# A change to a kernel

A Trainium2 kernel in raw Bass. Each change is traced through the code before it is run; then its result is given, and at the end why.

## The inputs

From the reference program:

~~~python
D_MODEL = 1024
BATCH = 1
SEQ = 256
DEPTH = 2
N_MIXERS = 2
N_META = 16
N_HEADS = 16
QK_NOPE_DIM = 64
QK_ROPE_DIM = 32
QK_HEAD_DIM = QK_NOPE_DIM + QK_ROPE_DIM
V_HEAD_DIM = 64
Q_LORA_RANK = 384
KV_LORA_RANK = 256
ROPE_THETA = 10000.0
Q_BLOCK = 128
POOL_WINDOWS = (2, 4, 8, 16)
N_POOL_GROUPS = len(POOL_WINDOWS)
POOL_GROUP_DIM = D_MODEL // N_POOL_GROUPS
D_FF = 2816
CONV_WIDTH = 3
NORM_EPS = 1e-6
N_MLA_LAYERS = len(range(0, DEPTH, N_MIXERS))
N_POOL_LAYERS = DEPTH - N_MLA_LAYERS
DEPTH_2 = 1
GLA_HEADS = 4
GLA_DK = 64
GLA_DV = 128
GLA_QK_DIM = GLA_HEADS * GLA_DK
GLA_V_DIM = GLA_HEADS * GLA_DV
GATE_RANK = 16
GATE_NORMALIZER = 16.0
CHUNK = 64
CONV_DIM = 512
IN_SPLITS = (GLA_QK_DIM, GLA_QK_DIM, GLA_V_DIM, GLA_V_DIM, GATE_RANK, CONV_DIM, CONV_DIM, CONV_DIM)
IN_DIM = sum(IN_SPLITS)
MIX_DIM = GLA_V_DIM + CONV_DIM
FFN_HIDDEN = int(math.ceil(8 * D_MODEL / 3 / 256) * 256)
PLE_DIM = 256
_drawn_inputs = setup_inputs
def setup_inputs(seed=0):
    out = dict(first_inputs(seed))
    for name, value in second_inputs(seed + 1).items():
        if name != "x":
            out[name + "_2"] = value
    return out
def setup_inputs(seed=0):
    import zlib
    import numpy as np
    out = dict(_drawn_inputs(seed))
    spreads = {}
    factors = {'ffn_conv_b': 4.541, 'b_gate_2': 7.221, 'gn_g_2': 7.096, 'ln2_g_2': 3.187, 'ln3_g_2': 8.0}
    for name, (base, spread) in spreads.items():
        noise = np.random.default_rng([zlib.crc32(name.encode()), seed]).standard_normal(out[name].shape)
        drawn = base * np.exp(spread * noise) if base else spread * noise
        out[name] = __import__('jax').numpy.asarray(drawn.astype(out[name].dtype))
    for name, factor in factors.items():
        out[name] = (out[name] * factor).astype(out[name].dtype)
    return out
~~~

## The kernel

This version passes the check below. Parts that the changes do not touch are left out, as marked.

~~~python
from contextlib import ExitStack
import numpy as np
import concourse.bass as bass
from concourse import mybir
F32 = mybir.dt.float32
F32R = mybir.dt.float32r
BF16 = mybir.dt.bfloat16
I32 = mybir.dt.int32
ALU = mybir.AluOpType
ACT = mybir.ActivationFunctionType
AX = mybir.AxisListType.X
BY_SQRT = ("a0", "cq", "ck", "a1", "post0", "f0", "fpost0", "post1", "f1", "fpost1", "out")
LOOPED = ("e", "fpost0", "fpost1")
P = 128
D = 1024
DC = D // P
META, SEQ = 16, 256
T1 = META + SEQ
HISTORY = 2
FF = 2816
FC = FF // P
NH, NOPE, ROPE, VD = 16, 64, 32, 64
# ... lines 23 to 25 left out
QT = [(0, 96), (96, 96), (192, 80)]
# ... lines 27 to 30 left out
WIN = sum(T1 - t0 for t0, _ in TT)
PTOFF = [0, T1, T1 + 176]
SCALE = float(NOPE + ROPE) ** -0.5
# ... lines 34 to 41 left out
SLOT = 24 * P
# ... lines 43 to 52 left out
PIECES = DC // 2
# ... lines 54 to 60 left out
SQUARES_IN_M = {"a0": T1, "f0": T1, "a1": T1, "f1": SEQ + HISTORY, "g": SEQ, "out": SEQ}
# ... lines 62 to 65 left out
    at = 0
# ... lines 67 to 89 left out
FIRST_UNIT, FIRST_BLOCK, UNITS, BLOCKS = {}, {}, [], []
for _name, _units, _tiles, _blocks, _eng in STREAM:
    FIRST_UNIT[_name], FIRST_BLOCK[_name] = len(UNITS), len(BLOCKS)
# ... lines 93 to 99 left out
        UNITS.append(dict(name=_name, u=_u, tiles=_tiles, first=len(BLOCKS) - _blocks, blocks=_blocks))
# ... lines 101 to 113 left out
    first = n
# ... lines 115 to 117 left out
def vector_cols(n):
    if not pool_share(n):
        return UNITS[n]["tiles"] * P
    return UNITS[n]["tiles"] * P // 3 if UNITS[n]["name"] == "uqn" else (3 * UNITS[n]["tiles"] // 4) * P
# ... lines 122 to 132 left out
    def step(self, name=None):
        self.n += 1
        if name is not None:
            self.marks[name] = (self.engine, self.n, self.label if self.i is not None else None)
        return self.sem, 1
    def now(self):
        return self.sem, self.n if self.i is None else self.i * self.stride + self.n
def program(nc, dram, marks, final):
    ctx = ExitStack()
    with ctx:
        def sb(name, shape, dt=F32, stack=None):
            return (stack or ctx).enter_context(nc.sbuf_tensor(name, shape, dt))
        def sem(name):
            return ctx.enter_context(nc.semaphore(name))
        step_sems = {e: sem(f"{e}_steps") for e in ("vector", "scalar", "pool", "tensor")}
        def done(name, i=None):
            engine, n, loop = marks.get(name, ("scalar", 1, None))
            stride = marks.get(("stride", engine, loop), 1)
            if final and name not in marks:
                raise KeyError(name)
            if isinstance(i, tuple):
                i, n = i[0], n - i[1] * stride
            return step_sems[engine], n if i is None else i * stride + n
        products = sem("products")
        high_parts, low_parts_v, low_parts_g = sem("high_parts"), sem("low_parts_v"), sem("low_parts_g")
        freed = {"v": sem("freed_v"), "a": sem("freed_a")}
        loaded = [sem("weights_loaded_0"), sem("weights_loaded_1")]
# ... lines 160 to 168 left out
        raw = [sb(f"raw{s}", [P, SLOT]) for s in range(2)]
        wh = [sb(f"w_high{s}", [P, SLOT], F32R) for s in range(2)]
        wl = [sb(f"w_low{s}", [P, SLOT], F32R) for s in range(2)]
# ... lines 172 to 176 left out
        uh = sb("u_high", [P, DC, T1], F32R)
        ul = sb("u_low", [P, DC, T1], F32R)
        acc = sb("acc", [P, 1, 3 * P])
        sq = sb("sq", [P, 2, T1])
# ... lines 181 to 192 left out
        p_products = sb("p_products", [P, DC, SEQ])
        mla = ExitStack()
        Q = sb("q_heads", [P, NH, T1], stack=mla)
# ... lines 196 to 242 left out
        bank = [ctx.enter_context(nc.psum_tensor(f"bank{b}", [P, 512], F32)) for b in range(8)]
        latent_sq = [sq[:, 0, 0:T1], sq[:, 1, 0:T1]] + [m[:, c, :] for c in (5, 6, 7)]
        def post1_square(c):
            return pool_sq[:, c, :]
# ... lines 247 to 259 stand in the diff
        p_raws = [by_blocks(p_raw)[:, :, half * DC // 2 * P:(half + 1) * DC // 2 * P] for half in range(2)]
        block = ctx.enter_context(nc.Block())
        def through(n):
            return UNITS[n]["first"] + UNITS[n]["blocks"]
        def first_pieces():
            w = UNITS[0]["tiles"] * P // PIECES
            return [slice(p * w, (p + 1) * w) for p in range(PIECES)]
        @block.sync
        def _(sp):
            sp.dma_start(par[:, 0:DC], dram["par"][:, 0:DC]).then_inc(gains_in, 16)
            for p, cols in enumerate(first_pieces()):
                sp.dma_start(h[:, 2 * p:2 * p + 2, :], dram["h0"][:, 2 * p:2 * p + 2, :]).then_inc(h_in[p], 16)
                sp.dma_start(first_weights[:, cols], dram["w_dq"][0, :, cols])\
                    .then_inc(loaded[0] if p == PIECES - 1 else pieces_in[p], 16)
            sp.dma_start(ident[:, :], dram["ident"]).then_inc(ident_in, 16)
            def slot_free(n, shared=True):
                sp.wait_ge(high_parts, n - 1)
                sp.wait_ge(low_parts_v, n - 1)
# ... lines 278 to 286 left out
            for name, units, tiles, _, _ in STREAM:
                n0, cols, src = FIRST_UNIT[name], tiles * P, dram["w_" + name]
                if units < 8:
                    for u in range(units):
# ... lines 291 to 295 left out
                        if n == 2:
                            sp.wait_ge(loaded[0], 16)
# ... lines 298 to 304 left out
                        sp.dma_start(dst, from_).then_inc(loaded[n % 2], 16)
# ... lines 306 to 318 left out
                else:
                    apart = 4 if pool_share(n0) != pool_share(n0 + 2) or not pool_share(n0 + 2) else 2 if not pool_share(n0 - 1) else 0
                    for u in range(apart):
                        slot_free(n0 + u, pool_share(n0 + u - 2))
                        sp.dma_start(raw[(n0 + u) % 2][:, 0:cols], src[u, :, :]).then_inc(loaded[(n0 + u) % 2], 16)
                    with sp.Fori(0, (units - apart) // 2) as i:
                        for k in range(apart, apart + 2):
                            n = 2 * i + (n0 + k)
                            slot_free(n, pool_share(n0 + k - 2))
                            sp.dma_start(raw[(n0 + k) % 2][:, 0:cols], src[2 * i + k, :, :])\
                                .then_inc(loaded[(n0 + k) % 2], 16)
# ... lines 330 to 347 left out
        def first_half(n):
            return vector_cols(n) // P // 2 * P
# ... lines 350 to 362 left out
        def _(pe):
            S = Steps("tensor", step_sems["tensor"], marks)
            def parts_ready(n, i=None):
                at = n + 1 if i is None else 2 * i + (n + 1)
                pe.wait_ge(high_parts, at)
                pe.wait_ge(low_parts_v, at)
                if pool_share(n):
                    pe.wait_ge(low_parts_g, at)
            def bank_free(b, i=None, stride=0):
                before = BLOCKS[b]["before"]
                if before is not None:
                    x = BLOCKS[before]
                    pe.wait_ge(freed[x["eng"]], x["freed"] if i is None else i * stride + x["freed"])
            def three(out, hi, lo, rhi, rlo, start, stop):
                nc.tensor.matmul(out, hi, rhi, start=start, stop=False)
                nc.tensor.matmul(out, hi, rlo, start=False, stop=False)
                return nc.tensor.matmul(out, lo, rhi, start=False, stop=stop)
            def weights(n, j):
                return wh[n % 2][:, j * P:(j + 1) * P], wl[n % 2][:, j * P:(j + 1) * P]
            def unit(n, T, xs, chunk_ready=None, middle=None, i=None, order=None, first_low=None, between={}):
                U = UNITS[n]
                nb, kc = U["blocks"], U["tiles"] // U["blocks"]
# ... lines 385 to 390 left out
                for at, k in enumerate(order or range(kc)):
# ... lines 392 to 396 left out
                    if first_low is not None and k * nb * P == first_half(n):
                        parts_ready(n)
                    if at in between:
                        between[at]()
                    out = [bank[BLOCKS[U["first"] + b]["bank"]][:, 0:T] for b in range(nb)]
                    if low_ready is not None:
                        for b in range(nb):
                            hi, lo = weights(n, k * nb + b)
                            nc.tensor.matmul(out[b], hi, xs[0][:, k, 0:T], start=at == 0, stop=False)
                            nc.tensor.matmul(out[b], lo, xs[0][:, k, 0:T], start=False, stop=False)
                        low_ready(k)
                    for b in range(nb):
                        hi, lo = weights(n, k * nb + b)
                        if low_ready is not None:
                            last = nc.tensor.matmul(out[b], hi, xs[1][:, k, 0:T], start=False, stop=at == kc - 1)
                        else:
# ... lines 413 to 419 stand in the diff
                for b in range(nb):
                    bank_free(U["first"] + b)
                for k in range(kc):
# ... lines 423 to 452 stand in the diff
                parts_ready(n)
                bank_free(b)
                for _ in range(times):
                    nc.tensor.matmul(bank[BLOCKS[b]["bank"]][:, 0:T1], whole(n)[:, 0:P], whole(n)[:, 0:T1], start=True, stop=True)
            def blocks_in_turn(n, T, operands, kc, first_low=None, first=0, middle=None, between={}):
                U = UNITS[n]
                if first_low is not None:
                    pe.wait_ge(*done(first_low))
                for b in range(U["blocks"]):
                    if b == first:
                        parts_ready(n)
                    if b in between:
                        between[b]()
                    bank_free(U["first"] + b)
                    for k in range(kc):
                        hi, lo = weights(n, k * U["blocks"] + b)
# ... lines 469 to 473 left out
                    last.then_inc(products, 1)
# ... lines 475 to 492 left out
            def chunk_sums(name, n, k):
                pe.wait_ge(*done(f"{name} sq {k}"))
# ... lines 495 to 516 left out
                    nc.tensor.matmul(bank[BLOCKS[b]["bank"]][:, 0:T1], wh[n % 2][:, at:at + P], wh[n % 2][:, at:at + T1],
                                     start=True, stop=True)
# ... lines 519 to 525 left out
                    nc.tensor.matmul(bank[BLOCKS[b]["bank"]][:, 0:P], ones[:, :], ones[:, :], start=True, stop=True)
# ... lines 527 to 530 left out
            def u_ready(name):
                def wait(c):
                    i, k = (c // 2, c % 2) if name == "e" and c < DC - 2 else (None, c)
                    pe.wait_ge(*done(f"{name} u high {k}", i))
                    pe.wait_ge(*done(f"{name} u low {k}", i))
                return wait
            def high_then_low(name):
                return (lambda c: pe.wait_ge(*done(f"{name} u high {c}")),
                        lambda c: pe.wait_ge(*done(f"{name} u low {c}")))
            def squares(a, n):
                return [acc[:, a, t0:t0 + w] for t0, w in token_tiles(n)]
            def p_block(b):
                if b == 0:
                    for k in range(2):
                        pe.wait_ge(*done(f"p weights low {k}"))
# ... lines 546 to 549 left out
                if b in (4, 6):
                    pe.wait_ge(freed["v"], BLOCKS[through(FIRST_UNIT["pool"]) - 5 + b // 2]["freed"])
                at = b % 2 * SEQ
                out = bank[EMBEDDING_BANKS[b // 2]][:, at:at + SEQ]
                for k in range(2):
                    half, at = b // 4, (k * DC // 2 + b % 4) * P
                    last = three(out, p_wh[half][:, at:at + P], p_wl[half][:, at:at + P], p_h[:, k, :], p_l[:, k, :], k == 0, k == 1)
                if b % 2 == 1:
                    last.then_inc(*S.step(f"p block {b // 2}"))
            def ffn_up(l, T, sums_name):
                n0 = FIRST_UNIT[f"up{l}"]
                us = (uh, ul)
# ... lines 562 to 568 stand in the diff
                unit(n0 + 1, T, us, second_unit_ready if l == 1 else u_ready("f0") if l == 0 else None, None if l == 2 else lambda: norm_rows(sums_name, token_rows(R_BANK, T)),
                     first_low=f"{sums_name} next low",
                     between={DC - 2: lambda: norm_rows(sums_name, token_rows(R_BANK, T))} if l == 2 else {})
                with pe.Fori(0, (FC - 2) // 2) as i:
                    for k in range(2):
# ... lines 574 to 605 left out
            for k in range(DC):
# ... lines 607 to 618 left out
                for b in range(3):
# ... lines 620 to 625 left out
                    if k == DC - 1:
                        last.then_inc(products, 1)
# ... lines 628 to 716 left out
            def out_chunks(chunks, u=0):
                n = FIRST_UNIT["wo"] + u
                for k in chunks:
# ... lines 720 to 728 left out
                    for b in range(2):
                        hi, lo = weights(n, k * 2 + b)
# ... lines 731 to 768 left out
            def pooled(c, tiles, low):
                half, at = c // 4, slice(c * 256, c * 256 + 256)
                for t in tiles:
                    t0, nt_ = QT[t]
# ... lines 773 to 776 left out
                    if half == 0:
                        last = nc.tensor.matmul(out, h[:, c, t0:t0 + nt_], pool_weights[:, at], start=c % 2 == 0, stop=c % 2 == 1)
                        if c == 3:
                            last.then_inc(products, 1)
# ... lines 781 to 786 left out
                    if c % 4 == 3:
                        last.then_inc(products, 1)
# ... lines 789 to 794 left out
            for c in range(DC):
                tiles = range(len(QT) - c // 4)
                if c < DC // 2:
                    pe.wait_ge(*done(f"a1 h {c}"))
                    pooled(c, tiles, False)
                    continue
                if c == DC // 2:
                    for i in range(2):
                        pe.wait_ge(*done(f"p products {i}"))
# ... lines 804 to 807 left out
            pe.wait_ge(*done(f"a1 acc {DC - 3}"))
# ... lines 809 to 811 left out
            for c in (DC - 2, DC - 1):
                pe.wait_ge(*done(f"a1 sq {c}"))
                last = tile_sums(c, m[:, c, :], c == DC - 1)
            last.then_inc(*S.step("a1 sums"))
# ... lines 816 to 819 left out
            for c in range(DC):
# ... lines 821 to 824 left out
                bank_free(b)
                for t, (t0, nt_) in enumerate(QT):
                    last = nc.tensor.matmul(bank[BLOCKS[b]["bank"]][:, t0:t0 + WIN_COLS[t]],
# ... lines 828 to 830 left out
                last.then_inc(products, 1)
            p_block(4)
            p_block(5)
            norm_sums("post1", f"post1 acc {DC - 3}", squares(0, T1), True, late=(DC - 2, DC - 1))
            p_block(6)
            norm_rows("post1", token_rows(R_BANK, T1))
            p_block(7)
# ... lines 838 to 845 stand in the diff
            keep_busy(FIRST_UNIT["gin_a"], 11)
            def level(l):
                if l == DIAGONAL:
                    pe.wait_ge(freed["v"], BLOCKS[FIRST_BLOCK["gin_k"] + 1]["freed"])
# ... lines 850 to 855 left out
                for pair in range(2):
                    for i in range(2):
                        if l == FAR and i:
                            continue
                        for half in range(2):
                            part = slice(64 * half, 64 * half + 64)
# ... lines 862 to 881 left out
            for v in range(2):
                n = FIRST_UNIT["gin_v"] + v
                parts_ready(n)
                for t in range(2):
# ... lines 886 to 893 left out
                    last.then_inc(products, 1)
# ... lines 895 to 952 left out
        def _(act):
            S = Steps("scalar", step_sems["scalar"], marks)
            def high(n, i=None, first=None, middle=None):
                cols, U = UNITS[n]["tiles"] * P, UNITS[n]
# ... lines 957 to 967 left out
            def whole_half(n, gain):
                act.wait_ge(loaded[n % 2], 16 * (n // 2 + 1))
                act.wait_ge(products, through(n - 2))
                width = UNITS[n]["blocks"] * P
                for k in range(DC // 2):
                    cs = slice(k * width, (k + 1) * width)
                    nc.scalar.activation(whole(n)[:, cs], raw[n % 2][:, cs], ACT.Copy, scale=pcol(gain, k))\
                        .then_inc(*((high_parts, 1) if k == DC // 2 - 1 else S.step()))
            def block_done(b, i=None, stride=0):
                act.wait_ge(products, b + 1 if i is None else i * stride + (b + 1))
            def square(name, c, src, T, sem_and_1, k=None, i=None):
                if name in SQUARES_IN_M:
                    nc.scalar.activation(m[:, c, 0:T], src, ACT.Square).then_inc(*sem_and_1)
                    return
                if i is not None and name != "e":
                    act.wait_ge(*done(f"{name} acc {k}", (i, 1)))
                elif i is not None:
                    pass
                elif c >= 2 and name in LOOPED:
                    act.wait_ge(*done(f"{name} acc {c % 2}", (DC - 4) // 2))
                elif c >= 2:
                    act.wait_ge(*done(f"{name} acc {c - 2}"))
                nc.scalar.activation(sq[:, (c if k is None else k) % 2, 0:T], src, ACT.Square).then_inc(*sem_and_1)
# ... lines 991 to 996 left out
            def u_high(name, c, T, t0, gain, k=None, i=None):
                label = c if k is None else k
                if i is not None:
                    act.wait_ge(*done(f"{name} acc {k}", (i, 1)))
                nc.scalar.activation(uh[:, c, 0:T], h[:, c, t0:t0 + T], ACT.Copy, scale=pcol(gain, c))\
                    .then_inc(*S.step(f"{name} u high {label}"))
                square(name, c, h[:, c, t0:t0 + T], T, S.step(f"{name} sq {label}"), k, i)
            def post(name, c, n, b, gain, k=None, i=None, stride=0):
# ... lines 1005 to 1008 left out
                nc.scalar.activation(m[:, c, 0:T], src, ACT.Copy, scale=pcol(gain, c)).then_inc(freed["a"], 1)
            def ffn_up(l, T, conv, skip=0):
                n0, b0 = FIRST_UNIT[f"up{l}"], FIRST_BLOCK[f"up{l}"]
                def x_high(turn_, j):
                    k, i = turn_
                    act.wait_ge(*done(f"x full {l} {k}", i))
                    nc.scalar.activation(xh[:, j, 0:T], xf[:, 0:T], ACT.Copy).then_inc(*S.step(f"x high {l} {k}"))
                def turn(j, place, before):
                    k, i = place
                    n = n0 + (j if i is None else 2 + int(k[1]))
                    U = UNITS[n]
                    def conv_parts():
                        if before is not None:
                            act.wait_ge(*done(f"x full {l} {k}", i))
                        for hf in range(2):
                            B = BLOCKS[U["first"] + hf]
                            act.wait_ge(freed["v"], B["freed"] if i is None else 4 * i + B["freed"])
                            nc.scalar.activation(cv[:, hf, 0:T], ur[:, hf, 2 + skip:2 + skip + T], ACT.Identity,
                                                 bias=pcol(f"cb{l}", hf * FC + j),
                                                 scale=pcol(f"cw{l}", (2 * 2 + hf) * FC + j))\
# ... lines 1029 to 1066 left out
                        pool_weights_in()
            def p_in_parts():
                act.wait_ge(p_weights_in, 16)
                for half in range(2):
                    nc.scalar.activation(by_blocks(p_wh[half]), p_raws[half], ACT.Copy).then_inc(*S.step(f"p weights high {half}"))
# ... lines 1072 to 1086 stand in the diff
                act.wait_ge(products, through(n - 2))
                for c in range(DC // 2):
                    cs = slice(c * 256, (c + 1) * 256)
                    nc.scalar.activation(pool_weights[:, cs], raw[n % 2][:, cs], ACT.Copy, scale=pcol("mix_pre1", c))\
                        .then_inc(*S.step())
                nc.scalar.activation(wh[n % 2][:, at:2 * at], raw[n % 2][:, at:2 * at], ACT.Copy).then_inc(high_parts, 1)
# ... lines 1093 to 1095 left out
            for p in range(PIECES):
                c = 2 * p
                act.wait_ge(h_in[p], 16)
                if p < PIECES - 1:
                    nc.scalar.activation(first_u[:, c, :], h[:, c, :], ACT.Copy, scale=pcol("mix_pre0", c))\
# ... lines 1101 to 1106 left out
            cols = first_pieces()[PIECES - 1]
            act.wait_ge(loaded[0], 16)
            nc.scalar.activation(wh[0][:, cols], first_weights[:, cols], ACT.Copy).then_inc(high_parts, 1)
# ... lines 1110 to 1114 left out
            def latent_squares(js):
                for j in js:
                    b = FIRST_BLOCK["dq"] + j
                    act.wait_ge(freed["v"], BLOCKS[b]["freed"])
                    nc.scalar.activation(latent_sq[j], m[:, j, :], ACT.Square).then_inc(*S.step(f"latent sq {j}"))
# ... lines 1120 to 1129 left out
            def uqn_high(i):
                if i == 0:
                    act.wait_ge(loaded[(n + 3) % 2], 16 * ((n + 3) // 2 + 1))
                    act.wait_ge(products, through(n + 1))
                to, of = (some_blocks(t[(n + 3) % 2], *UQN_PARTS[i]) for t in (wh, raw))
                nc.scalar.activation(to, of, ACT.Copy).then_inc(*(S.step(f"uqn high {i}") if i < 3 else (high_parts, 1)))
# ... lines 1136 to 1140 left out
            nc.scalar.activation(mask_b[:, :], cmask[:, :], ACT.Copy).then_inc(*S.step())
            nc.scalar.activation(ident_b[:, :], ident[0:96, 0:96], ACT.Copy).then_inc(*S.step("bf16 mask"))
            def heads_out(name, dst, blocks):
                for b in blocks:
                    block_done(FIRST_BLOCK[name] + b)
                    src = bank[BLOCKS[FIRST_BLOCK[name] + b]["bank"]]
                    nc.scalar.activation(dst[0:64, 2 * b, :], src[0:64, 0:T1], ACT.Copy).then_inc(*S.step())
# ... lines 1148 to 1158 left out
            for s in range(NH + 4):
# ... lines 1160 to 1170 left out
                if s < NH:
                    act.wait_ge(*done(f"neg max {s}"))
                    X, Y = bank[s % 2], bank[2 + s % 2]
                    for t, src in enumerate((X[0:96, 0:96], X[0:96, 96:288], Y[0:80, 0:T1])):
                        nq, at, w = QT[t][1], (0, 96, 288)[t], src.shape[1]
                        step = S.step(f"exp {s}")
                        nc.scalar.activation(Pp[0:nq, s % 3, at:at + w], src, ACT.Exp, bias=nb[0:nq, s % 2, t:t + 1],
                                             scale=SCALE, accum_out=sm[0:nq, s % 3, t:t + 1]).then_inc(*step)
# ... lines 1179 to 1196 left out
            for c in range(DC):
                act.wait_ge(*done(f"f0 h {c}"))
                u_high("f0", c, T1, 0, "ffn_pre0")
            rms("f0", 3)
            ffn_up(0, T1, True)
            ffn_down(0)
            def keep_p_products(i):
                act.wait_ge(*done(f"p block {i}"))
                nc.scalar.activation(flat(p_products[:, 2 * i:2 * i + 2, :]), bank[EMBEDDING_BANKS[i]][:, :], ACT.Copy)\
                    .then_inc(*S.step(f"p products {i}"))
            for c in range(DC):
                act.wait_ge(*done(f"a1 h {c}"))
                if c < DC // 2:
                    square("a1", c, h[:, c, :], T1, S.step(f"a1 sq {c}"))
                else:
# ... lines 1212 to 1218 stand in the diff
                b, nt_ = FIRST_BLOCK["pool"] + half * len(QT) + t, QT[t][1]
                block_done(b)
                nc.scalar.activation(pz[0:nt_, t, half * 512:(half + 1) * 512], bank[BLOCKS[b]["bank"]][0:nt_, :],
                                     ACT.Copy, scale=nr[0:nt_, t:t + 1]).then_inc(freed["a"], 1)
            n = FIRST_UNIT["pool"]
            for c in range(DC):
                b = FIRST_BLOCK["pool"] + 2 * len(QT) + c
                block_done(b)
                nc.scalar.activation(post1_square(c), bank[BLOCKS[b]["bank"]][:, 0:T1], ACT.Square,
                                     scale=pcol("pool_scale", c)).then_inc(*S.step(f"post1 sq {c}"))
            rms("post1", 3)
            high(n + 2)
            keep_p_products(2)
# ... lines 1232 to 1246 stand in the diff
            T = SEQ
            for c in range(DC):
                act.wait_ge(*done(f"g h {c}"))
                u_high("g", c, T, META, "ln1")
            n = FIRST_UNIT["gin_a"]
# ... lines 1252 to 1257 left out
            def keep_gla_values(v):
                for t in range(2):
# ... lines 1260 to 1262 left out
                    nc.scalar.activation(gv[:, t, v * 256:(v + 1) * 256], bank[BLOCKS[b]["bank"]][:, 0:256],
                                         ACT.Copy, scale=nr[:, t:t + 1]).then_inc(freed["a"], 1)
# ... lines 1265 to 1274 left out
            def conv_y_high(j):
                act.wait_ge(*done(f"conv y {j}"))
                nc.scalar.activation(xh[:, 4 + j, 0:T], xf[:, 0:T], ACT.Copy).then_inc(*S.step(f"conv y high {j}"))
# ... lines 1278 to 1300 left out
            for pair in range(2):
                src = bank[6 + pair][:, :]
                nc.scalar.activation(m[:, 4 + 2 * pair:6 + 2 * pair, 0:T], src.rearrange("p (a t) -> p a t", a=2),
                                     ACT.Copy).then_inc(*S.step())
# ... lines 1305 to 1366 left out
        def _(dve):
            S = Steps("vector", step_sems["vector"], marks)
            def low(n, i=None, first=None, middle=None):
                cols, split = vector_cols(n), 0
# ... lines 1371 to 1383 left out
            def u_low(name, c, T, t0, gain, k=None, i=None):
                label = c if k is None else k
                dve.wait_ge(*done(f"{name} u high {label}", i))
                nc.vector.scalar_tensor_tensor(ul[:, c, 0:T], h[:, c, t0:t0 + T], pcol(gain, c),
                                               uh[:, c, 0:T].bitcast(F32), ALU.mult, ALU.subtract)\
                    .then_inc(*S.step(f"{name} u low {label}"))
# ... lines 1390 to 1432 left out
                nc.vector.tensor_tensor(out, bank[BLOCKS[b]["bank"]][:, 0:T], rows[:, 0:T], ALU.mult)\
# ... lines 1434 to 1436 left out
            def add_post(name, nxt, gain, T, t0, unit):
# ... lines 1438 to 1442 left out
                def scale(c):
# ... lines 1444 to 1457 left out
                half, cols, at = first_half(unit), vector_cols(unit), unit % 2
# ... lines 1459 to 1464 left out
            def ffn_up(l, T, conv, name, skip=0):
                n0, T_in = FIRST_UNIT[f"up{l}"], T + skip
# ... lines 1467 to 1568 left out
            cols = first_pieces()[PIECES - 1]
# ... lines 1570 to 1647 left out
                    nc.vector.tensor_tensor(m[:, 4 * hf + q4, :], bank[BLOCKS[b]["bank"]][:, 0:T1], rope[:, hf, :],
                                            ALU.mult).then_inc(*signal)
# ... lines 1650 to 1654 left out
                nc.vector.tensor_copy(V[0:nq, t, half * 512:(half + 1) * 512], bank[BLOCKS[b]["bank"]][0:nq, :])\
                    .then_inc(freed["v"], 1)
            def att_low(pair):
                dve.wait_ge(*done(f"att out {pair} high"))
                nc.vector.tensor_tensor(ul[:, pair, :], bank[6 + pair % 2][:, 0:T1], uh[:, pair, :].bitcast(F32),
                                        ALU.subtract).then_inc(*S.step(f"att out {pair} low"))
            def first_wo_low(i):
                n = FIRST_UNIT["wo"]
                cs = slice(i * 2 * P, (i + 1) * 2 * P)
                dve.wait_ge(high_parts, n + 1)
                nc.vector.tensor_tensor(wl[n % 2][:, cs], raw[n % 2][:, cs], wh[n % 2][:, cs].bitcast(F32), ALU.subtract)\
                    .then_inc(*(S.step() if i < DC - 1 else (low_parts_v, 1)))
            def second_wo_low(half):
                n = FIRST_UNIT["wo"] + 1
                cs = slice(0, DC * P) if half == 0 else slice(DC * P, vector_cols(n))
                dve.wait_ge(high_parts, n + 1)
                nc.vector.tensor_tensor(wl[n % 2][:, cs], raw[n % 2][:, cs], wh[n % 2][:, cs].bitcast(F32), ALU.subtract)\
                    .then_inc(*(S.step("second wo low") if half == 0 else (low_parts_v, 1)))
# ... lines 1673 to 1703 left out
                    keep_values(5)
                if 4 <= s < 12:
                    first_wo_low(s - 4)
                if s in (NH + 1, NH + 2):
                    second_wo_low(s - NH - 1)
# ... lines 1709 to 1720 stand in the diff
            normed = bank[NORM_BANK][:, 64:64 + T1], bank[spare][:, 0:T1], bank[BLOCKS[UNITS[n + 1]["first"]]["bank"]][:, 0:T1]
            def scale_post0(c):
                if c >= 3:
                    dve.wait_ge(*done(f"f0 h {c - 3}"))
                nc.vector.tensor_tensor(normed[c % 3], m[:, c, 0:T1], bank[R_BANK][:, 0:T1], ALU.mult)\
                    .then_inc(*S.step(f"post0 normed {c}"))
            def add_post0(c):
                dve.wait_ge(*done(f"post0 normed {c}"))
                nc.vector.tensor_tensor(h[:, c, :], h[:, c, :], normed[c % 3], ALU.add).then_inc(*S.step(f"f0 h {c}"))
# ... lines 1730 to 1736 left out
            dve.wait_ge(*done("f0 next high"))
            half, cols, at = first_half(n + 1), vector_cols(n + 1), (n + 1) % 2
            nc.vector.tensor_tensor(wl[at][:, 0:half], raw[at][:, 0:half], wh[at][:, 0:half].bitcast(F32), ALU.subtract)\
                .then_inc(*S.step("f0 next low"))
            for c in range(DC // 2):
                u_low("f0", c, T1, 0, "ffn_pre0")
            norm("f0", tiles_of(T1))
            dve.wait_ge(high_parts, n + 2)
            nc.vector.tensor_tensor(wl[at][:, half:cols], raw[at][:, half:cols], wh[at][:, half:cols].bitcast(F32), ALU.subtract)\
                .then_inc(low_parts_v, 1)
# ... lines 1747 to 1754 left out
            def scale_fpost0(c):
                if c >= 3:
                    dve.wait_ge(*done(f"a1 h {c - 3}"))
                nc.vector.tensor_tensor(normed[c % 3], m[:, c, 0:T1], bank[R_BANK][:, 0:T1], ALU.mult)\
                    .then_inc(*S.step(f"fpost0 normed {c}"))
            def add_fpost0(c):
                dve.wait_ge(*done(f"fpost0 normed {c}"))
                nc.vector.tensor_tensor(h[:, c, :], h[:, c, :], normed[c % 3], ALU.add).then_inc(*S.step(f"a1 h {c}"))
# ... lines 1763 to 1765 left out
            for c in range(1, DC):
# ... lines 1767 to 1769 left out
                if c > DC // 2:
                    u_low("a1", c - 1, T1, 0, "mix_pre1")
            u_low("a1", DC - 1, T1, 0, "mix_pre1")
            norm("a1", len(QT))
# ... lines 1774 to 1777 left out
                nc.vector.tensor_scalar(pz[0:nt_, t, half * 512:(half + 1) * 512], bank[BLOCKS[b]["bank"]][0:nt_, :],
                                        nr[0:nt_, t:t + 1], None, ALU.mult).then_inc(freed["v"], 1)
            for c in range(DC):
                b = FIRST_BLOCK["pool"] + 2 * len(QT) + c
# ... lines 1782 to 1792 stand in the diff
            n = FIRST_UNIT["up1"] + 1
            normed = bank[NORM_BANK][:, 64:64 + T1], bank[3 * (n % 2) + 2][:, 0:T1], xf[:, 0:T1]
            T_in, t0 = SEQ + HISTORY, META - HISTORY
            def scale_post1(c):
                if c >= 3:
                    dve.wait_ge(*done(f"f1 h {c - 3}"))
                nc.vector.tensor_tensor(normed[c % 3], m[:, c, 0:T1], bank[R_BANK][:, 0:T1], ALU.mult)\
                    .then_inc(*S.step(f"post1 normed {c}"))
            def add_post1(c):
                dve.wait_ge(*done(f"post1 normed {c}"))
                nc.vector.tensor_tensor(h[:, c, :], h[:, c, :], normed[c % 3], ALU.add).then_inc(*S.step(f"f1 h {c}"))
            scale_post1(0)
            add_post1(0)
            scale_post1(1)
            for c in range(1, DC):
# ... lines 1808 to 1816 stand in the diff
                .then_inc(*S.step("f1 next low"))
            for c in range(DC // 2):
                u_low("f1", c, T_in, t0, "ffn_pre1")
# ... lines 1820 to 1825 stand in the diff
            add_post("fpost1", "g", "ln1", T, META, FIRST_UNIT["down1"] + DC + 1)
            norm("g", tiles_of(T))
            keep_rows("g", T)
            n, b = FIRST_UNIT["gin_a"], FIRST_BLOCK["gin_a"]
# ... lines 1830 to 1832 left out
                nc.vector.scalar_tensor_tensor(gq[:, pair * T:(pair + 1) * T], bank[BLOCKS[b + 1 + pair]["bank"]][:, 0:T],
                                               float(GDK) ** -0.5, rows[:, 0:T], ALU.mult, ALU.mult)\
# ... lines 1835 to 1839 left out
            for pair in range(2):
                nc.vector.tensor_scalar(pre[:, pair * T:(pair + 1) * T], bank[6 + pair][:, 0:T],
                                        pcol("b_gate", pair), None, ALU.add).then_inc(*S.step("gate inputs"))
# ... lines 1843 to 1906 left out
            def conv_low(j, half):
                at, split, cols = (n + 6 + j) % 2, first_half(n + 6 + j), vector_cols(n + 6 + j)
                dve.wait_ge(high_parts, n + 7 + j)
                cs, signal = (slice(split, cols), (low_parts_v, 1)) if half else (slice(0, split), S.step(f"conv unit {j} low"))
# ... lines 1911 to 1970 left out
                nc.vector.tensor_tensor(h[:, c, META:T1], h[:, c, META:T1], bank[BLOCKS[b]["bank"]][:, 0:T], ALU.add)\
# ... lines 1972 to 1982 left out
            half, cols = first_half(n), vector_cols(n)
# ... lines 1984 to 1986 left out
            dve.wait_ge(high_parts, n + 1)
            nc.vector.tensor_tensor(wl[n % 2][:, half:cols], raw[n % 2][:, half:cols], wh[n % 2][:, half:cols].bitcast(F32),
                                    ALU.subtract).then_inc(low_parts_v, 1)
# ... lines 1990 to 2005 left out
            for u in range(4):
# ... lines 2007 to 2009 left out
                def gated(b):
                    c = 2 * u + b
                    dve.wait_ge(*done(f"ple gate {c}"))
                    nc.vector.tensor_tensor(cv[:, b, 0:T], cv[:, b, 0:T], p_products[:, c, :], ALU.mult).then_inc(*S.step())
# ... lines 2014 to 2022 left out
            nc.vector.tensor_tensor(m[:, DC - 1, 0:T], h[:, DC - 1, META:T1], h[:, DC - 1, META:T1], ALU.mult)\
                .then_inc(*S.step(f"out sq {DC - 1}"))
            norm("out", tiles_of(T))
            dve.wait_ge(*done("out rows"))
            for c in range(DC):
                nc.vector.scalar_tensor_tensor(m[:, c, 0:T], h[:, c, META:T1], pcol("lnf", c), bank[R_BANK][:, 0:T],
                                               ALU.mult, ALU.mult).then_inc(*S.step(f"final {c}"))
        @block.gpsimd
        def _(pool):
            S = Steps("pool", step_sems["pool"], marks)
            def low(n, i=None):
                if not pool_share(n):
                    return
                at = slice(vector_cols(n), UNITS[n]["tiles"] * P)
                pool.wait_ge(high_parts, n + 1 if i is None else 2 * i + (n + 1))
                nc.gpsimd.tensor_tensor(wl[n % 2][:, at], raw[n % 2][:, at], wh[n % 2][:, at].bitcast(F32),
                                        ALU.subtract).then_inc(low_parts_g, pool_counts(n))
            def clear(after, start=EPS_SHARE):
                pool.wait_ge(*done(f"{after} sums"))
                nc.gpsimd.memset(acc[:, 0, 0:T1], start).then_inc(*S.step())
# ... lines 2043 to 2049 stand in the diff
                x = m[:, c, 0:T] if name in SQUARES_IN_M else post1_square(c) if name == "post1" else sq[:, label % 2, 0:T]
                nc.gpsimd.tensor_tensor(acc[:, a, 0:T], acc[:, a, 0:T], x, ALU.add).then_inc(*step)
            def up_lows(l):
                n0 = FIRST_UNIT[f"up{l}"]
                if pool_share(n0 + 2):
# ... lines 2055 to 2145 left out
def _layout(x):
# ... lines 2147 to 2161 left out
    cols = []
# ... lines 2163 to 2193 left out
    par.update(q_norm=f("mla_q_norm")[0], kv_norm=f("mla_kv_norm")[0], pool_scale=f("pool_scale")[0],
               ln1=f("ln1_g_2")[0], ln2=f("ln2_g_2")[0], ln3=f("ln3_g_2")[0], lnf=f("lnf_g_2"),
               b_gate=f("b_gate_2")[0], conv2=f("conv_w_2")[0], gn=f("gn_g_2")[0])
# ... lines 2197 to 2207 left out
    for w in WINDOWS:
        mean = np.where((t <= t2) & (t > t2 - w), 1.0 / np.minimum(t2 + 1, w), 0.0) - (t == t2)
        tiles = np.zeros((P, WIN))
        for i, (t0, n) in enumerate(TT):
# ... lines 2212 to 2218 left out
def kernel(**inputs):
# ... lines 2220 to 2223 left out
    for final in (False, True):
        nc = bacc.Bacc("TRN2", target_bir_lowering=False, num_devices=1)
        dram = {name: nc.dram_tensor(f"{name}_dram", a.shape, mybir.dt.from_np(a.dtype), kind="ExternalInput").ap()
                for name, a in arrays.items()}
        dram["out"] = nc.dram_tensor("out_dram", (P, DC, SEQ), F32, kind="ExternalOutput").ap()
# ... lines 2229 to 2232 left out
~~~

## The check

Each version is built for the chip and then run in the instruction-level simulator with its race detector on. The run must end, and the outputs must be finite and agree with the reference within bounds. A version can fail by a data race, a semaphore race, a deadlock, NaN or inf, wrong values, a read of memory that it has not written, or a refusal by the build. The simulator fills memory that was never written with NaN and refuses most reads of bytes that still belong to an earlier tile.

## Change 1, to the kernel above

~~~diff
--- before.py
+++ after.py
@@ -247,13 +247,13 @@
         def some_blocks(t, b0, b1):
             return t[:, 0:QC * 8 * P].rearrange("p (k c) -> p k c", k=QC)[:, :, b0 * P:b1 * P]
         def whole(n):
-            return p_raw
+            return p_raw if UNITS[n]["name"] == "up0" else f1_weights
         def pcol(name, j=0, n=1):
             return par[:, bass.ds(PCOLS[name] + j, n)]
         flat = lambda t: t.rearrange("p a t -> p (a t)")
         pool_weights = flat(pool_sq[:, :, :])
         first_weights, first_u = flat(K[:, :, :]), Q[:, 0:DC, :]
-        p_raw, f1_weights = flat(p_products[:, :, :]), flat(Q[:, 0:DC // 2, :])
+        p_raw, f1_weights = flat(p_products[:, :, :]), flat(Q[:, 0:DC, :])
         p_wh = p_first_high[:, :], flat(uh[:, 0:DC // 2, :])[:, 0:DC * P]
         p_wl = p_first_low[:, :], flat(ul[:, 0:DC // 2, :])[:, 0:DC * P]
         by_blocks = lambda t: t.rearrange("p (k c) -> p k c", k=2)
@@ -413,7 +413,7 @@
                             last = three(out[b], hi, lo, xs[0][:, k, 0:T], xs[1][:, k, 0:T], at == 0, at == kc - 1)
                         if at == kc - 1:
                             last.then_inc(products, 1)
-            def whole_unit(n, T, h_ready):
+            def whole_unit(n, T, h_ready, t0=0):
                 U = UNITS[n]
                 nb, kc = U["blocks"], U["tiles"] // U["blocks"]
                 parts_ready(n)
@@ -423,30 +423,9 @@
                     h_ready(k)
                     for b in range(nb):
                         tile = slice((k * nb + b) * P, (k * nb + b + 1) * P)
-                        last = nc.tensor.matmul(bank[BLOCKS[U["first"] + b]["bank"]][:, 0:T], whole(n)[:, tile], h[:, k, 0:T],
+                        last = nc.tensor.matmul(bank[BLOCKS[U["first"] + b]["bank"]][:, 0:T], whole(n)[:, tile], h[:, k, t0:t0 + T],
                                                 start=k == 0, stop=k == kc - 1)
                         if k == kc - 1:
-                            last.then_inc(products, 1)
-            def half_whole_unit(n, T, t0):
-                U, ready = UNITS[n], high_then_low("f1")
-                parts_ready(n)
-                for b in range(2):
-                    bank_free(U["first"] + b)
-                for k in range(DC):
-                    if k < DC // 2:
-                        pe.wait_ge(*done(f"f1 h {k}"))
-                    else:
-                        ready[0](k)
-                        ready[1](k)
-                    for b in range(2):
-                        out = bank[BLOCKS[U["first"] + b]["bank"]][:, 0:T]
-                        if k < DC // 2:
-                            tile = slice((k * 2 + b) * P, (k * 2 + b + 1) * P)
-                            nc.tensor.matmul(out, f1_weights[:, tile], h[:, k, t0:t0 + T], start=k == 0, stop=False)
-                            continue
-                        hi, lo = weights(n, k * 2 + b)
-                        last = three(out, hi, lo, uh[:, k, 0:T], ul[:, k, 0:T], False, k == DC - 1)
-                        if k == DC - 1:
                             last.then_inc(products, 1)
             def keep_busy_whole(n, times):
                 b = UNITS[n]["first"]
@@ -562,7 +541,7 @@
                 if l == 0:
                     whole_unit(n0, T, lambda k: pe.wait_ge(*done(f"f0 h {k}")))
                 elif l == 1:
-                    half_whole_unit(n0, T, META - HISTORY)
+                    whole_unit(n0, T, lambda k: pe.wait_ge(*done(f"f1 h {k}")), META - HISTORY)
                 else:
                     unit(n0, T, us, high_then_low(sums_name))
                 norm_sums(sums_name, f"{sums_name} acc {DC - 2}", squares(0, T), True)
@@ -838,8 +817,7 @@
             def second_unit_ready(k):
                 if k == 0:
                     pe.wait_ge(*done("p products 3"))
-                if k < DC // 2:
-                    u_ready("f1")(k)
+                u_ready("f1")(k)
             ffn_up(1, SEQ + HISTORY, "f1")
             ffn_down(1, SEQ)
             norm_rows("fpost1", token_rows(R_BANK, SEQ))
@@ -1072,15 +1050,6 @@
                 act.wait_ge(p_in, 16)
                 for k in range(2):
                     nc.scalar.activation(p_h[:, k, :], cv[:, k, 0:SEQ], ACT.Copy).then_inc(*S.step(f"p high {k}"))
-            def f1_weights_in():
-                n, at = FIRST_UNIT["up1"], first_half(FIRST_UNIT["up1"])
-                act.wait_ge(loaded[n % 2], 16 * (n // 2 + 1))
-                act.wait_ge(products, through(n - 2))
-                for c in range(DC // 2):
-                    cs = slice(c * 2 * P, (c + 1) * 2 * P)
-                    nc.scalar.activation(f1_weights[:, cs], raw[n % 2][:, cs], ACT.Copy, scale=pcol("ffn_pre1", c))\
-                        .then_inc(*S.step())
-                nc.scalar.activation(wh[n % 2][:, at:2 * at], raw[n % 2][:, at:2 * at], ACT.Copy).then_inc(high_parts, 1)
             def pool_weights_in():
                 n, at = FIRST_UNIT["pool"], first_half(FIRST_UNIT["pool"])
                 act.wait_ge(loaded[n % 2], 16 * (n // 2 + 1))
@@ -1212,7 +1181,7 @@
                     u_high("a1", c, T1, 0, "mix_pre1")
                 if c in (1, 2):
                     keep_p_products(c - 1)
-            f1_weights_in()
+            whole_half(FIRST_UNIT["up1"], "ffn_pre1")
             rms("a1", 3)
             act.wait_ge(*done("a1 1/rms"))
             for half, t in ((0, 0), (0, 2), (1, 1)):
@@ -1232,15 +1201,9 @@
             T_in, t0 = SEQ + HISTORY, META - HISTORY
             for c in range(DC):
                 act.wait_ge(*done(f"f1 h {c}"))
-                if c < DC // 2:
-                    square("f1", c, h[:, c, t0:t0 + T_in], T_in, S.step(f"f1 sq {c}"))
-                else:
-                    u_high("f1", c, T_in, t0, "ffn_pre1")
+                u_high("f1", c, T_in, t0, "ffn_pre1")
                 if c == 2:
                     keep_p_products(3)
-            for c in range(DC // 2):
-                nc.scalar.activation(uh[:, c, 0:T_in], h[:, c, t0:t0 + T_in], ACT.Copy, scale=pcol("ffn_pre1", c))\
-                    .then_inc(*S.step(f"f1 u high {c}"))
             rms("f1", 3)
             ffn_up(1, SEQ, True, HISTORY)
             ffn_down(1)
@@ -1709,12 +1672,14 @@
             att_low(NH // 2 - 1)
             for u in range(2):
                 low(FIRST_UNIT["wo"] + u + 2)
+            def other_half(n, gain):
+                dve.wait_ge(high_parts, n + 1)
+                by_chunk = lambda t: t[:, UNITS[n]["tiles"] * P // 2:UNITS[n]["tiles"] * P].rearrange("p (k c) -> p k c", k=DC // 2)
+                nc.vector.tensor_tensor(by_chunk(whole(n)), by_chunk(raw[n % 2]),
+                                        pcol(gain, DC // 2, DC // 2).unsqueeze(2)
+                                        .to_broadcast([P, DC // 2, UNITS[n]["blocks"] * P]), ALU.mult).then_inc(low_parts_v, 1)
             n = FIRST_UNIT["up0"]
-            dve.wait_ge(high_parts, n + 1)
-            by_chunk = lambda t: t[:, UNITS[n]["tiles"] * P // 2:UNITS[n]["tiles"] * P].rearrange("p (k c) -> p k c", k=DC // 2)
-            nc.vector.tensor_tensor(by_chunk(whole(n)), by_chunk(raw[n % 2]),
-                                    pcol("ffn_pre0", DC // 2, DC // 2).unsqueeze(2)
-                                    .to_broadcast([P, DC // 2, UNITS[n]["blocks"] * P]), ALU.mult).then_inc(low_parts_v, 1)
+            other_half(n, "ffn_pre0")
             norm("post0", tiles_of(T1))
             dve.wait_ge(*done("post0 rows"))
             spare = 3 * ((n + 1) % 2) + 2
@@ -1782,11 +1747,7 @@
                 dve.wait_ge(*done(f"post1 sq {c}"))
                 nc.vector.tensor_scalar(m[:, c, :], bank[BLOCKS[b]["bank"]][:, 0:T1], psg[:, c:c + 1], None, ALU.mult)\
                     .then_inc(freed["v"], 1)
-            n = FIRST_UNIT["up1"]
-            at, half, cols = n % 2, first_half(n), vector_cols(n)
-            dve.wait_ge(high_parts, n + 1)
-            nc.vector.tensor_tensor(wl[at][:, half:cols], raw[at][:, half:cols], wh[at][:, half:cols].bitcast(F32), ALU.subtract)\
-                .then_inc(low_parts_v, 1)
+            other_half(FIRST_UNIT["up1"], "ffn_pre1")
             dve.wait_ge(freed["v"], BLOCKS[FIRST_BLOCK["pool"] + 2 * len(QT) + DC - 1]["freed"])
             norm("post1", tiles_of(T1))
             dve.wait_ge(*done("post1 rows"))
@@ -1808,9 +1769,6 @@
                 if c + 1 < DC:
                     scale_post1(c + 1)
                 add_post1(c)
-                if c > DC // 2:
-                    u_low("f1", c - 1, T_in, t0, "ffn_pre1")
-            u_low("f1", DC - 1, T_in, t0, "ffn_pre1")
             half, cols, at = first_half(n), vector_cols(n), n % 2
             dve.wait_ge(high_parts, n + 1)
             nc.vector.tensor_tensor(wl[at][:, 0:half], raw[at][:, 0:half], wh[at][:, 0:half].bitcast(F32), ALU.subtract)\
@@ -1820,6 +1778,8 @@
             norm("f1", tiles_of(T_in))
             nc.vector.tensor_tensor(wl[at][:, half:cols], raw[at][:, half:cols], wh[at][:, half:cols].bitcast(F32), ALU.subtract)\
                 .then_inc(low_parts_v, 1)
+            for c in range(DC // 2, DC):
+                u_low("f1", c, T_in, t0, "ffn_pre1")
             ffn_up(1, SEQ, True, "f1", HISTORY)
             ffn_down_lows(1)
             T = SEQ
@@ -2043,7 +2003,7 @@
             def add_square(name, c, T, ready, a=0, k=None):
                 label = c if k is None else k
                 pool.wait_ge(*ready)
-                if name in SQUARES_IN_M and name not in ("f0", "out") and (name not in ("a1", "f1") or c >= DC // 2):
+                if name in SQUARES_IN_M and name not in ("f0", "f1", "out") and (name != "a1" or c >= DC // 2):
                     pool.wait_ge(*done(f"{name} u low {c}"))
                 pool.wait_ge(*S.now())
                 step = S.step(f"{name} acc {label}")
~~~

### Trace

1. The hunks, in order.
 - `whole(n)` now returns `f1_weights` for units other than up0.
 - `f1_weights` grows from `Q[:, 0:4, :]` to `Q[:, 0:8, :]`.
 - `whole_unit` gains `t0`, and `half_whole_unit` goes away.
 - `ffn_up(1)` on PE calls `whole_unit` with waits on `f1 h {k}`.
 - `second_unit_ready` waits on `u_ready("f1")` for all eight chunks.
 - On ACT, `f1_weights_in` is replaced by `whole_half(FIRST_UNIT["up1"], "ffn_pre1")`.
 - The ACT f1 loop calls `u_high` for every chunk, and the late loop that wrote `uh[:, 0:4]` is removed. This touches `uh` and `m`.
 - On DVE, `other_half` becomes a function, called for up0 and up1. The low-part write of `wl` for up1's first unit goes. The `u_low("f1", 4..7)` calls move to after the norm.
 - On Pool, `add_square` no longer waits for `f1 u low`.

2. Weight size. Is the larger view big enough? A unit with 2 blocks and 8 chunks takes 8·2·128 = 2048 columns, and `Q[:, 0:8, :]` gives 8·272 = 2176. The writes are columns 0:1024 from ACT (4 chunks of 256) and 1024:2048 from DVE, so every column read by PE has a writer. Q belongs to the `mla` stack. Whether a later tensor lies over its chunks 4 to 7 is decided in left-out lines, so nothing is concluded there.

3. Semaphores for that unit. `whole_half` waits `loaded[n % 2]` and `products`, then raises `high_parts` once on k = 3. `other_half` waits `high_parts` at n+1 and raises `low_parts_v` once. The old pair did one increment each as well. The old code copied `at:2*at` as the second half and subtracted `half:cols`. With chunk width 256 and four chunks, `at` must be 1024, so `vector_cols` is 2048 and the unit has no Pool share. The counts stay the same.

4. Operands of the f1 matmul. Stationary `whole(n)` is F32 and moving `h[:, k, 14:272]` is F32, 258 columns into one bank, under the 512 limit. Multiplying by the gain happens in the weights: ACT uses `pcol(gain, k)` for chunks 0..3, DVE a broadcast of gain columns 4..7. The values are consistent, and `start=k == 0` opens each bank. That closes.

5. Pool's removed wait. `add_square("f1", ...)` reads `m[:, c, 0:T]`, and its `ready` argument is passed by callers in left-out lines. The square follows `u_high` in ACT's stream with its own step, `f1 sq {c}`. The removed `u low` wait concerned `ul`, which Pool does not read here. With the f1 low parts now written after `norm("f1")`, keeping that wait would have closed a cycle; its removal matches the move.

6. Now the ACT loop for f1. Old code: for c < 4 only `square`, which writes `m`; `uh[:, 0:4]` was written after the loop. Why was it held back? `p_wh = p_first_high[:, :], flat(uh[:, 0:DC // 2, :])[:, 0:DC * P]` places the second half of the embedding weights in `uh[:, 0:4]`, flat columns 0:1024. `p_block(b)` for b = 4..7 reads `p_wh[1]` at `at = (k * 4 + b % 4) * P`. For b = 7 this is 384:512 with k = 0 and 896:1024 with k = 1.

7. New writes to `uh`. `u_high` writes `uh[:, c, 0:258]`, chunk pitch 272:
 - c = 0: flat columns 0:258.
 - c = 1: flat columns 272:530, which contains 384:512.
 - c = 2: flat columns 544:802.
 - c = 3: flat columns 816:1074, which contains 896:1024.

8. Is c = 1 ordered after `p_block(7)`? PE issues `p_block(6)`, `norm_rows("post1", ...)`, then `p_block(7)`. ACT's f1 loop waits only `act.wait_ge(*done(f"f1 h {c}"))` before `u_high`. `f1 h 1` comes from `add_post1(1)` on DVE, which follows `dve.wait_ge(*done("post1 rows"))`, and that mark belongs to the norm rows in front of `p_block(7)`. The DVE steps `scale_post1` and `add_post1` read `m`, `bank[R_BANK]` and `h`, with waits on their own steps. None of those printed lines waits for `p block 3`.

9. Could another ACT wait in front close it? Before the loop stand `rms("post1", 3)`, `high(n + 2)` and `keep_p_products(2)`. The last waits `p block 2`, raised by b = 5. The wait on `p block 3`, raised by b = 7, is in `keep_p_products(3)`, placed at `if c == 2`, after `u_high("f1", 0)`, `(1)` and `(2)` have been issued. Chunk 3 is therefore covered, since its write comes after that wait. Chunk 0 overlaps blocks 4 and 5 and two columns of block 6, all in front of the norm rows on PE, and the Trainium skill's TensorE page says matmuls start and complete in program order, so those reads are finished. Chunk 1 has no such cover.

10. Could program order or engine behaviour close it? ACT and PE have separate instruction streams, joined only by semaphores, by the Trainium skill's architecture page. `p_block(7)` also takes six matmuls after the norm rows; nothing makes DVE or ACT count them. The write of `uh[:, 1, 0:258]` and the read of columns 384:512 are unordered, and a late PE would use f1 activations as embedding weights.

11. The low side. `p_wl[1]` is `flat(ul[:, 0:4])`. `u_low("f1", 1)` now waits only for `f1 u high 1`, which no longer follows `p block 3`; the intervening wait `high_parts, n + 1` is for the weights of ACT's `high(n + 2)`, which stands in front of its f1 loop. This is a possible second instance of the same hazard.

12. Weighing. Weight halves, counts and matmul operands hold. The removed deferral of `uh[:, 0:4]` carried the ordering against `p_block(7)`; chunk 1 now writes it unordered on every schedule as a happens-before matter. A forecast of a data race on `uh` between ACT and PE follows.

Verdict before the run: it fails with a data race (chance of passing: 4 in 100).

### Result

The version failed with a data race.

~~~text
RaceCondition: Single-core race (core 0)
WRITE(u_high) without proper synchronization with prior op READ(u_high) which is PE instruction #2489, but this WRITE is only synchronized with PE instructions through #2487.
Prior Instruction I-2440 :  PE Matmult out=[dt.float32@bank3_set+256:[[512, 128], [1, 256]]] in=[dt.float32r@p_low_set:[[512, 128], [1, 256]], dt.float32r@u_high_set+384:[[2176, 128], [1, 128]]] start_tensor_calc=False stop_tensor_calc=False tile_size=(128, 128) tile_position=(0, 0) 
Current Instruction I-5766 : ACT Activation wait:S[vector_steps]>=405 out=[dt.float32r@u_high_set+272:[[2176, 128], [1, 258]]] in=[dt.float32@h_set+286:[[2176, 128], [1, 258]], 0, dt.float32@par_set+41:[[476, 128], [1, 1]], 0] func=ActivationFunctionType.Copy  update:S[scalar_steps]++1
~~~

## Trying a fix

Steps 7 to 9 found it: the ACT write at `u_high_set+272`, 258 wide, is `u_high("f1", 1)`; the PE read at `+384`, 128 wide, is `p_block(7)`, k = 0. Synchronization through #2487 misses #2489. `keep_p_products(3)` must precede chunk 1, which also orders step 11's `u_low`.

~~~diff
--- before.py
+++ after.py
@@ -1202,7 +1202,7 @@
             for c in range(DC):
                 act.wait_ge(*done(f"f1 h {c}"))
+                if c == 1:
+                    keep_p_products(3)
                 u_high("f1", c, T_in, t0, "ffn_pre1")
-                if c == 2:
-                    keep_p_products(3)
             rms("f1", 3)
             ffn_up(1, SEQ, True, HISTORY)
~~~

The wait on `p block 3` covers all matmuls of `p_block(7)` before chunks 1 to 3 are written, and `u_low` follows through `f1 u high`. PE reaches that block without needing `f1 u high 1`, so no cycle appears, and no count changes. The remaining risk is a fault hidden by the first one: whatever left-out lines place over `Q[:, 4:8]`, or the order of `norm("f1")` and the late low parts. Chance of passing: 82 in 100.

The patched version passed the check.

The run confirms that with the wait on "p block 3" before chunk 1 the check passes; it does not test the `ul` side alone, and the patched version was not run on a chip. The patch cures the fault and keeps all of the change. It gives up any overlap of `u_high` for chunks 1 and 2 with `p_block(7)`; chunk 2 does not touch that block's bytes, but it stands behind chunk 1 in ACT's stream. The printed code shows no further place to mend.

## Why change 1 failed

Bytes of a buffer with a second name may be rewritten only after every reader that still needs those bytes through that name is finished. The old loop wrote `uh[:, 0:4]` after `keep_p_products(3)`, which protected these lines. The Trainium skill's architecture page calls unsynchronized access to the same memory a real hazard. A chip could therefore load f1 activations as embedding weights if PE ran late; not run there.

The trace in hindsight. The forecast was right. Steps 6 to 9 decided it, and they hold: chunk 0 touches two columns of block 6, chunk 2 misses block 7, and chunk 3 already followed `keep_p_products(3)`.

Steps 8 and 9 leaned on the unprinted bodies of `norm_rows`, `rms` and `high`; the message settles that none of them orders this pair. Step 2 left open what lies over chunks 4 to 7 of `Q`; the patched version keeps that view and passes.

Step 11's second hazard, `u_low("f1", 1)` over `ul`, is likely but not named by the message. The patched version does not have it, because "f1 u high 1" now follows "p block 3".

To carry over. When a deferred write is moved earlier, list every other name for its buffer, and check that each reader of the written bytes through those names is ordered before the new write. A wait a few instructions later in the same loop does not do that.
